# Program-order issue of all Sync-queue DMAs in the hybrid conv/attention layer kernel

A Trainium2 kernel in Tile, reviewed for correctness before it was run.

## The reference

~~~python
import math
import jax, jax.numpy as jnp
from jax import lax
import numpy as np
D_MODEL = 2048
BATCH = 1
SEQ = 2048
DEPTH = 1
D_MIX = D_MODEL
C_CONV = D_MIX // 2
HEAD_DIM = 64
N_HEADS = (D_MIX - C_CONV) // HEAD_DIM
N_KV = 2
GROUP = N_HEADS // N_KV
ATTN_W = N_HEADS * HEAD_DIM
KV_W = N_KV * HEAD_DIM
CONV_WIDTH = 31
WINDOW = 128
BLOCK = 128
LN_EPS = 1e-5
NEG_INF = -1e30
DEEPNORM_ALPHA = (2 * DEPTH) ** 0.25
DEEPNORM_BETA = (8 * DEPTH) ** -0.25
SPLIT_SIZES = (C_CONV, C_CONV, C_CONV, ATTN_W, KV_W, KV_W, ATTN_W)
D_IN = sum(SPLIT_SIZES)
SPLIT_POINTS = tuple(int(p) for p in np.cumsum(SPLIT_SIZES)[:-1])
kernel_name = "hybrid_conformer_conv_swa_sink_deepnorm"
def layer_norm(x, g, b):
    xf = x.astype(jnp.float32)
    mu = jnp.mean(xf, axis=-1, keepdims=True)
    var = jnp.mean(jnp.square(xf - mu), axis=-1, keepdims=True)
    y = (xf - mu) * lax.rsqrt(var + LN_EPS)
    return (y * g.astype(jnp.float32) + b.astype(jnp.float32)).astype(x.dtype)
def conformer_conv_branch(u_val, u_glu, conv_w, conv_b, ln_g, ln_b):
    h = u_val * jax.nn.sigmoid(u_glu)
    h = lax.conv_general_dilated(
        h, conv_w[:, None, :].astype(h.dtype), window_strides=(1,),
        padding=[(CONV_WIDTH - 1, 0)],
        dimension_numbers=("NWC", "WIO", "NWC"),
        feature_group_count=C_CONV) + conv_b
    h = layer_norm(h, ln_g, ln_b)
    return jax.nn.silu(h)
def swa_sink_attention(q, k, v, sinks):
    B, S, _ = q.shape
    nb = S // BLOCK
    q = q.reshape(B, nb, BLOCK, N_KV, GROUP, HEAD_DIM)
    k = k.reshape(B, nb, BLOCK, N_KV, HEAD_DIM)
    v = v.reshape(B, nb, BLOCK, N_KV, HEAD_DIM)
    pad = ((0, 0), (1, 0), (0, 0), (0, 0), (0, 0))
    kk = jnp.concatenate([jnp.pad(k, pad)[:, :-1], k], axis=2)
    vv = jnp.concatenate([jnp.pad(v, pad)[:, :-1], v], axis=2)
    scale = HEAD_DIM ** -0.5
    scores = jnp.einsum("bnqkgd,bnskd->bnkgqs", q, kk).astype(jnp.float32) * scale
    qi = jnp.arange(BLOCK)[:, None]
    si = jnp.arange(2 * BLOCK)[None, :]
    diff = qi + BLOCK - si
    band = (diff >= 0) & (diff < WINDOW)
    blk = jnp.arange(nb)[:, None, None]
    valid = band[None] & ((blk > 0) | (si >= BLOCK)[None])
    scores = jnp.where(valid[None, :, None, None], scores, NEG_INF)
    sink = sinks.astype(jnp.float32).reshape(1, 1, N_KV, GROUP, 1, 1)
    m = jnp.maximum(jnp.max(scores, axis=-1, keepdims=True), sink)
    p = jnp.exp(scores - m)
    denom = jnp.sum(p, axis=-1, keepdims=True) + jnp.exp(sink - m)
    probs = (p / denom).astype(vv.dtype)
    out = jnp.einsum("bnkgqs,bnskd->bnqkgd", probs, vv)
    return out.reshape(B, S, ATTN_W)
def hybrid_layer(x, w_in, b_in, conv_w, conv_b, conv_ln_g, conv_ln_b, sinks,
                 w_out, b_out, ln_g, ln_b):
    proj = jnp.einsum("bsd,de->bse", x, w_in) + b_in
    c_val, c_glu, c_gate, q, k, v, a_gate = jnp.split(proj, SPLIT_POINTS, axis=-1)
    y_conv = conformer_conv_branch(c_val, c_glu, conv_w, conv_b, conv_ln_g, conv_ln_b)
    y_conv = y_conv * jax.nn.silu(c_gate)
    y_attn = swa_sink_attention(q, k, v, sinks) * jax.nn.silu(a_gate)
    y = jnp.concatenate([y_conv, y_attn], axis=-1)
    y = jnp.einsum("bse,ed->bsd", y, w_out) + b_out
    return layer_norm(DEEPNORM_ALPHA * x + y, ln_g, ln_b)
def setup_inputs(seed: int = 0) -> dict:
    key = jax.random.key(seed)
    ks = jax.random.split(key, 12)
    f32 = jnp.float32
    x = jax.random.normal(ks[0], (BATCH, SEQ, D_MODEL), f32)
    w_in = jax.random.normal(ks[1], (DEPTH, D_MODEL, D_IN), f32) * D_MODEL ** -0.5
    b_in = jax.random.normal(ks[2], (DEPTH, D_IN), f32) * 0.02
    conv_w = jax.random.normal(ks[3], (DEPTH, CONV_WIDTH, C_CONV), f32) * CONV_WIDTH ** -0.5
    conv_b = jax.random.normal(ks[4], (DEPTH, C_CONV), f32) * 0.02
    conv_ln_g = 1.0 + 0.1 * jax.random.normal(ks[5], (DEPTH, C_CONV), f32)
    conv_ln_b = 0.02 * jax.random.normal(ks[6], (DEPTH, C_CONV), f32)
    sinks = 0.5 * jax.random.normal(ks[7], (DEPTH, N_HEADS), f32)
    w_out = (jax.random.normal(ks[8], (DEPTH, D_MIX, D_MODEL), f32)
             * D_MIX ** -0.5 * DEEPNORM_BETA)
    b_out = jax.random.normal(ks[9], (DEPTH, D_MODEL), f32) * 0.02
    ln_g = 1.0 + 0.1 * jax.random.normal(ks[10], (DEPTH, D_MODEL), f32)
    ln_b = 0.02 * jax.random.normal(ks[11], (DEPTH, D_MODEL), f32)
    return {"x": x, "w_in": w_in, "b_in": b_in, "conv_w": conv_w, "conv_b": conv_b,
            "conv_ln_g": conv_ln_g, "conv_ln_b": conv_ln_b, "sinks": sinks,
            "w_out": w_out, "b_out": b_out, "ln_g": ln_g, "ln_b": ln_b}
def reference(x, w_in, b_in, conv_w, conv_b, conv_ln_g, conv_ln_b, sinks,
              w_out, b_out, ln_g, ln_b):
    h = x
    for l in range(DEPTH):
        h = hybrid_layer(h, w_in[l], b_in[l], conv_w[l], conv_b[l], conv_ln_g[l],
                         conv_ln_b[l], sinks[l], w_out[l], b_out[l], ln_g[l], ln_b[l])
    return h
_drawn_inputs = setup_inputs
def setup_inputs(seed=0):
    import zlib
    import numpy as np
    out = dict(_drawn_inputs(seed))
    spreads = {}
    factors = {'b_in': 8.0,
     'conv_b': 8.0,
     'conv_ln_g': 3.658,
     'conv_ln_b': 8.0,
     'sinks': 8.0,
     'b_out': 3.325,
     'ln_b': 2.926}
    for name, (base, spread) in spreads.items():
        noise = np.random.default_rng([zlib.crc32(name.encode()), seed]).standard_normal(out[name].shape)
        drawn = base * np.exp(spread * noise) if base else spread * noise
        out[name] = __import__('jax').numpy.asarray(drawn.astype(out[name].dtype))
    for name, factor in factors.items():
        out[name] = (out[name] * factor).astype(out[name].dtype)
    return out
~~~

## The kernel before

This version passed the check below.

~~~python
from collections import deque
import concourse.bass as bass
import concourse.tile as tile
from concourse import mybir
from concourse.masks import make_identity, make_lower_triangular, make_upper_triangular
from concourse._compat import with_exitstack
F32 = mybir.dt.float32
F32R = mybir.dt.float32r
I32 = mybir.dt.int32
U32 = mybir.dt.uint32
AF = mybir.ActivationFunctionType
ALU = mybir.AluOpType
AX = mybir.AxisListType
P = 128
S = 2048
D = 2048
CC = 1024
NH = 16
HD = 64
TAPS = 31
EPS = 1e-5
ALPHA = 2.0 ** 0.25
NEG = -1e30
SC = 512
NCH = S // SC
NB = SC // P
KT = D // P
NSLOT = 69
PRODS = (1, 2, 6, 5, 3, 7, 4)
O_BIN, O_CW, O_CB, O_CG, O_CBE, O_SK = 0, 42, 42 + 248, 298, 306, 314
NCONST = 330
def col_tiles():
    order = [("k", 0), ("v", 0), ("cval", 0), ("cglu", 0)]
    for r, convs in enumerate(((1, 2), (3,), (4, 5), (6, 7))):
        order += [("ag", 2 * r), ("ag", 2 * r + 1), ("q", 2 * r), ("q", 2 * r + 1)]
        for j in convs:
            order += [("cval", j), ("cglu", j)]
    order += [("cgate", j) for j in range(8)]
    return order
@with_exitstack
def hybrid_layer_kernel(ctx, tc, x, xT, w_first, w_in, w_out, consts, b_out, ln_g, ln_b, out):
    nc = tc.nc
    V, A, G, T = nc.vector, nc.scalar, nc.gpsimd, nc.tensor
    ORDER = col_tiles()
    const = ctx.enter_context(tc.tile_pool(name="const", bufs=1))
    slots = ctx.enter_context(tc.tile_pool(name="slots", bufs=NSLOT))
    wraw = ctx.enter_context(tc.tile_pool(name="wraw", bufs=3))
    wspl = ctx.enter_context(tc.tile_pool(name="wspl", bufs=3))
    hpool = ctx.enter_context(tc.tile_pool(name="hpool", bufs=3))
    small = ctx.enter_context(tc.tile_pool(name="small", bufs=4))
    dram = ctx.enter_context(tc.tile_pool(name="dram", bufs=1, space=bass.MemoryType.DRAM))
    ps_acc = ctx.enter_context(tc.tile_pool(name="ps_acc", bufs=2, space=bass.MemoryType.PSUM))
    ps_cv = ctx.enter_context(tc.tile_pool(name="ps_cv", bufs=2, space=bass.MemoryType.PSUM))
    ps_sc = ctx.enter_context(tc.tile_pool(name="ps_sc", bufs=1, space=bass.MemoryType.PSUM))
    ps_pt = ctx.enter_context(tc.tile_pool(name="ps_pt", bufs=1, space=bass.MemoryType.PSUM))
    ps_pv = ctx.enter_context(tc.tile_pool(name="ps_pv", bufs=1, space=bass.MemoryType.PSUM))
    def slot(name, dt=F32):
        return slots.tile([P, 512], dt, tag="slot", name=name)
    def acc_bank(name):
        return ps_acc.tile([P, 512], F32, tag="acc", name=name)
    def cv_bank(name):
        return ps_cv.tile([P, 512], F32, tag="cv", name=name)
    def left_banks(name):
        return [f(f"{name}_{i}") for i, f in enumerate((acc_bank, acc_bank, cv_bank, cv_bank))]
    def score_banks(name):
        sc = ps_sc.tile([P, 2, 512], F32, tag="sc", name=f"{name}_s")
        return [sc[:, 0, :], sc[:, 1, :]]
    def right_banks(name):
        return score_banks(name) + [ps_pt.tile([P, 512], F32, tag="pt", name=f"{name}_t"),
                                    ps_pv.tile([P, 512], F32, tag="pv", name=f"{name}_v")]
    cst = const.tile([P, NCONST], F32, name="cst")
    ident = const.tile([P, P], F32, name="ident")
    make_identity(nc, ident)
    m_le = const.tile([P, P], F32, name="m_le")
    make_upper_triangular(nc, m_le, val=1.0, diag=True)
    m_gt = const.tile([P, P], F32, name="m_gt")
    make_lower_triangular(nc, m_gt, val=1.0, diag=False)
    m_jgt = const.tile([P, P], F32, name="m_jgt")
    make_upper_triangular(nc, m_jgt, val=1.0, diag=False)
    ones = const.tile([P, P], F32R, name="ones")
    G.memset(ones.bitcast(F32), 1.0 / CC)
    negc = const.tile([P, 1], F32, name="negc")
    G.memset(negc, NEG)
    carry = const.tile([P, 8, 30], F32, name="carry")
    G.memset(carry, 0.0)
    ks = [const.tile([P, 5 * P], F32R, name=f"ks{kv}") for kv in range(2)]
    kl = [const.tile([P, 5 * P], F32R, name=f"kl{kv}") for kv in range(2)]
    for t in ks:
        G.memset(t[:, 4 * P:5 * P].bitcast(F32), 0.0)
    for t in kl:
        G.memset(t.bitcast(F32), 0.0)
    vt = const.tile([P, 5, 2, P], F32R, name="vt")
    G.memset(vt.bitcast(F32), 0.0)
    def bc(t):
        return t.unsqueeze(1).broadcast_to([P, 4, P])
    def bin_col(t):
        return cst[:, O_BIN + t:O_BIN + t + 1]
    def copy(dst, src):
        A.activation(out=dst, in_=src, func=AF.Copy)
    def lo_part(eng, dst, src, hi):
        eng.tensor_tensor(out=dst, in0=src, in1=hi.bitcast(F32), op=ALU.subtract)
    def rsqrt_steps(v, y, tmp):
        st = [
            lambda: V.tensor_scalar(out=tmp.bitcast(I32), in0=v.bitcast(I32), scalar1=1, scalar2=None,
                                    op0=ALU.logical_shift_right),
            lambda: V.tensor_scalar(out=y.bitcast(I32), in0=tmp.bitcast(I32), scalar1=-1, scalar2=1597463007,
                                    op0=ALU.mult, op1=ALU.add),
        ]
        for _ in range(3):
            st += [
                lambda: V.tensor_tensor(out=tmp, in0=v, in1=y, op=ALU.mult),
                lambda: V.tensor_tensor(out=tmp, in0=tmp, in1=y, op=ALU.mult),
                lambda: V.tensor_scalar(out=tmp, in0=tmp, scalar1=-0.5, scalar2=1.5, op0=ALU.mult, op1=ALU.add),
                lambda: V.tensor_tensor(out=y, in0=y, in1=tmp, op=ALU.mult),
            ]
        return st
    def half_silu_parts(src, scale, bias, name):
        u, t = slot(name + "u"), slot(name + "t")
        A.activation(out=u, in_=src, func=AF.Identity, scale=scale, bias=bias)
        A.activation(out=t, in_=src, func=AF.Tanh, scale=scale, bias=bias)
        return u, t
    def silu_mul(dst, u, t):
        V.scalar_tensor_tensor(out=dst, in0=t, scalar=1.0, in1=u, op0=ALU.add, op1=ALU.mult)
    xraw = {}
    xs = {}
    yr = {}
    yraw = {}
    yc = {}
    bg = deque()
    later = []
    st = {}
    def run_bg(n):
        for _ in range(min(n, len(bg))):
            bg.popleft()()
    def run_all():
        run_bg(len(bg))
    half = const.tile([P, 42 + 16], F32, name="half")
    nsink = const.tile([P, 16], F32, name="nsink")
    def load_consts():
        nc.sync.dma_start(out=cst, in_=consts)
        V.tensor_scalar(out=half[:, 0:42], in0=cst[:, O_BIN:O_BIN + 42], scalar1=0.5, scalar2=None, op0=ALU.mult)
        V.tensor_scalar(out=half[:, 42:58], in0=cst[:, O_CG:O_CG + 16], scalar1=0.5, scalar2=None, op0=ALU.mult)
        V.tensor_scalar(out=nsink, in0=cst[:, O_SK:O_SK + 16], scalar1=-1.0, scalar2=None, op0=ALU.mult)
    def load_x(c, k):
        t = xraw[c, k] = slot(f"xr{c}_{k}")
        nc.sync.dma_start(out=t, in_=xT[c, k])
    def split_x(c, k):
        t = xraw.pop((c, k))
        hi, lo = slot(f"xh{c}_{k}", F32R), slot(f"xl{c}_{k}", F32R)
        copy(hi, t)
        lo_part(V, lo, t, hi)
        xs[c, k] = (hi, lo)
    def conv_steps(c, j, h):
        def wt(t):
            return cst[:, O_CW + j * TAPS + t:O_CW + j * TAPS + t + 1]
        r = {}
        def first():
            r[0] = cv_bank(f"cv0_{c}_{j}")
            V.tensor_scalar(out=r[0], in0=h[:, 0:SC], scalar1=wt(0), scalar2=cst[:, O_CB + j:O_CB + j + 1],
                            op0=ALU.mult, op1=ALU.add)
        def second():
            r[1] = cv_bank(f"cv1_{c}_{j}")
            V.tensor_scalar(out=r[1], in0=h[:, 1:1 + SC], scalar1=wt(1), scalar2=None, op0=ALU.mult)
        def tap(t):
            def f():
                a = r[t % 2]
                o = a
                if t == TAPS - 2:
                    o = r["tmp"] = slot(f"cvt_{c}_{j}")
                V.scalar_tensor_tensor(out=o, in0=h[:, t:t + SC], scalar=wt(t), in1=a, op0=ALU.mult, op1=ALU.add)
            return f
        def last():
            a = st["conv", j] = slot(f"conv{c}_{j}")
            V.tensor_tensor(out=a, in0=r["tmp"], in1=r[0], op=ALU.add)
            if j == 0:
                st["csum"] = a
            else:
                s = slot(f"csum{c}_{j}")
                G.tensor_tensor(out=s, in0=st["csum"], in1=a, op=ALU.add)
                st["csum"] = s
            if j == 7:
                split_sum("csplit", st["csum"], f"cs{c}")
        return [first, second] + [tap(t) for t in range(2, TAPS)] + [last]
    def split_sum(key, src, name):
        hi, lo = st[key] = slot(name + "h", F32R), slot(name + "l", F32R)
        copy(hi, src)
        lo_part(V, lo, src, hi)
    def mean_bcast(key, name):
        hi, lo = st.pop(key)
        ps = cv_bank(name)
        T.matmul(ps, ones, hi, start=True, stop=False)
        T.matmul(ps, ones, lo, start=False, stop=True)
        return ps
    def conv_mean(c):
        ps = mean_bcast("csplit", f"mu{c}")
        mu = slot(f"mus{c}")
        copy(mu, ps)
        def sub(j):
            def f():
                a = st["conv", j]
                V.tensor_tensor(out=a, in0=a, in1=mu, op=ALU.subtract)
                q = slot(f"sq{c}_{j}")
                A.activation(out=q, in_=a, func=AF.Square)
                if j == 0:
                    st["vsum"] = q
                else:
                    s = slot(f"vsum{c}_{j}")
                    G.tensor_tensor(out=s, in0=st["vsum"], in1=q, op=ALU.add)
                    st["vsum"] = s
                if j == 7:
                    split_sum("vsplit", st["vsum"], f"vs{c}")
            return f
        bg.extend(sub(j) for j in range(8))
    def conv_var(c):
        ps = mean_bcast("vsplit", f"var{c}")
        v, y, tmp = slot(f"v{c}"), slot(f"rstd{c}"), slot(f"nt{c}")
        V.tensor_scalar(out=v, in0=ps, scalar1=EPS, scalar2=None, op0=ALU.add)
        bg.extend(rsqrt_steps(v, y, tmp))
        def fin(j):
            def f():
                a = st["conv", j]
                V.tensor_tensor(out=a, in0=a, in1=y, op=ALU.mult)
                u, t = half_silu_parts(a, half[:, 42 + j:43 + j], half[:, 50 + j:51 + j], f"cn{c}_{j}")
                silu_mul(u, u, t)
                V.tensor_tensor(out=u, in0=u, in1=st["gate", j], op=ALU.mult)
                store_y(c, 8 + j, u)
            return f
        st["fins"] = [fin(j) for j in range(8)]
    def att_scores(c, r, b):
        sc = ps_sc.tile([P, 4, 256], F32, tag="sc", name=f"sc{c}_{r}_{b}")
        for kv in range(2):
            for i in range(2):
                qs = st["q", 2 * r + i][kv]
                o = sc[:, kv * 2 + i, :]
                T.matmul(o, qs[:, b * P:(b + 1) * P], ks[kv][:, b * P:b * P + 256], start=True, stop=False)
                T.matmul(o, qs[:, b * P:(b + 1) * P], kl[kv][:, b * P:b * P + 256], start=False, stop=True)
        pr = slot(f"pr{c}_{r}_{b}")
        p3 = pr.rearrange("p (u j) -> p u j", u=4)
        copy(p3, sc[:, :, P:256])
        if c == 0 and b == 0:
            V.copy_predicated(out=p3, mask=bc(m_jgt).bitcast(U32), data=negc.unsqueeze(2).broadcast_to([P, 4, P]))
        else:
            V.copy_predicated(out=p3, mask=bc(m_jgt).bitcast(U32), data=sc[:, :, 0:P])
        sm = small.tile([P, 5, 4], F32, tag="sm", name=f"sm{c}_{r}_{b}")
        V.tensor_reduce(out=sm[:, 0, :], in_=p3, op=ALU.max, axis=AX.X)
        V.scalar_tensor_tensor(out=sm[:, 1, :], in0=sm[:, 0, :], scalar=-(HD ** -0.5), in1=nsink[:, 4 * r:4 * r + 4],
                               op0=ALU.mult, op1=ALU.min)
        V.tensor_tensor(out=sm[:, 2, :], in0=sm[:, 1, :], in1=cst[:, O_SK + 4 * r:O_SK + 4 * r + 4], op=ALU.add)
        for u in range(4):
            A.activation(out=p3[:, u, :], in_=p3[:, u, :], func=AF.Exp, scale=HD ** -0.5, bias=sm[:, 1, u:u + 1],
                         accum_out=sm[:, 3, u:u + 1])
        A.activation(out=sm[:, 4, :], in_=sm[:, 2, :], func=AF.Exp)
        V.tensor_tensor(out=sm[:, 3, :], in0=sm[:, 3, :], in1=sm[:, 4, :], op=ALU.add)
        V.reciprocal(out=sm[:, 0, :], in_=sm[:, 3, :])
        V.tensor_tensor(out=p3, in0=p3, in1=sm[:, 0, :].unsqueeze(2).broadcast_to([P, 4, P]), op=ALU.mult)
        st["p", r, b] = pr
    def att_transpose(c, r, b):
        pr = st.pop(("p", r, b))
        pt = ps_pt.tile([P, 4, P], F32, tag="pt", name=f"pt{c}_{r}_{b}")
        for u in range(4):
            T.transpose(out=pt[:, u, :], in_=pr[:, u * P:(u + 1) * P], identity=ident)
        res = []
        for n, m in (("c", m_le), ("u", m_gt)):
            raw = slot(f"pm{n}{c}_{r}_{b}")
            hi, lo = slot(f"ph{n}{c}_{r}_{b}", F32R), slot(f"pl{n}{c}_{r}_{b}", F32R)
            V.tensor_tensor(out=raw.rearrange("p (u j) -> p u j", u=4), in0=pt, in1=bc(m), op=ALU.mult)
            copy(hi, raw)
            lo_part(G, lo, raw, hi)
            res.append((hi, lo))
        st["pm", r, b] = res
    def att_values(c, r, b):
        res = st.pop(("pm", r, b))
        pv = ps_pv.tile([P, 2, 256], F32, tag="pv", name=f"pv{c}_{r}_{b}")
        for kv in range(2):
            mv = slice(kv * 256, kv * 256 + 256)
            mm = []
            for n, (hi, lo) in enumerate(res):
                v = vt[:, b + 1 - n]
                mm.append((pv[:, kv, :], v[:, kv, :], hi[:, mv]))
                mm.append((pv[0:HD, kv, :], v[:, kv, 0:HD], lo[:, mv]))
            mm = [mm[0], mm[1], mm[3], mm[2]]
            for n, (o, l, m) in enumerate(mm):
                T.matmul(o, l, m, start=(n == 0), stop=(n == len(mm) - 1))
        o = small.tile([P, 2, P], F32, tag="o", name=f"o{c}_{r}_{b}")
        of = o.rearrange("p i q -> p (i q)")
        cols = slice(b * P, (b + 1) * P)
        for kv in range(2):
            rows, other = slice(kv * HD, (kv + 1) * HD), slice((1 - kv) * HD, (2 - kv) * HD)
            copy(of[rows], pv[other, kv, :])
            V.tensor_tensor(out=of[rows], in0=of[rows], in1=pv[rows, kv, :], op=ALU.add)
        for i in range(2):
            e = 2 * r + i
            if b == 0:
                yr[c, e] = slot(f"ya{c}_{e}")
            V.tensor_tensor(out=yr[c, e][:, cols], in0=o[:, i, :], in1=st["ag", e][:, cols], op=ALU.mult)
            if b == NB - 1:
                store_y(c, e, yr.pop((c, e)))
    def evac_in(c, t, kind, j, ps):
        b1, bh = bin_col(t), half[:, t:t + 1]
        if kind == "cval":
            u = st["u"] = slot(f"gu{c}_{j}")
            A.activation(out=u, in_=ps, func=AF.Identity, scale=0.5, bias=bh)
        elif kind == "cglu":
            g = slot(f"gt{c}_{j}")
            A.activation(out=g, in_=ps, func=AF.Tanh, scale=0.5, bias=bh)
            h = hpool.tile([P, SC + 30], F32, tag="h", name=f"h{c}_{j}")
            G.tensor_copy(out=h[:, 0:30], in_=carry[:, j, :])
            silu_mul(h[:, 30:30 + SC], st["u"], g)
            G.tensor_copy(out=carry[:, j, :], in_=h[:, SC:SC + 30])
            bg.extend(conv_steps(c, j, h))
        elif kind == "k":
            for t in (*ks, *kl):
                copy(t[:, 0:P], t[:, 4 * P:5 * P].bitcast(F32))
            for kv in range(2):
                rows = slice(kv * HD, (kv + 1) * HD)
                for dst in (rows, slice((1 - kv) * HD, (2 - kv) * HD)):
                    A.activation(out=ks[kv][dst, P:5 * P], in_=ps[rows], func=AF.Identity, bias=b1[rows])
                V.scalar_tensor_tensor(out=kl[kv][rows, P:5 * P], in0=ps[rows], scalar=b1[rows],
                                       in1=ks[kv][rows, P:5 * P].bitcast(F32), op0=ALU.add, op1=ALU.subtract)
        elif kind == "q":
            st["q", j] = [slot(f"q{kv}_{c}_{j}", F32R) for kv in range(2)]
            for kv in range(2):
                qs = st["q", j][kv]
                rows, other = slice(kv * HD, (kv + 1) * HD), slice((1 - kv) * HD, (2 - kv) * HD)
                A.activation(out=qs[rows], in_=ps[rows], func=AF.Identity, bias=b1[rows])
                V.scalar_tensor_tensor(out=qs[other], in0=ps[rows], scalar=b1[rows], in1=qs[rows].bitcast(F32),
                                       op0=ALU.add, op1=ALU.subtract)
        elif kind == "v":
            raw = slot(f"vraw{c}")
            A.activation(out=raw, in_=ps, func=AF.Identity, bias=b1)
            copy(vt[:, 0], vt[:, 4].bitcast(F32))
            pt = ps_pt.tile([P, 4, P], F32, tag="pt", name=f"vT{c}")
            for b in range(NB):
                T.transpose(out=pt[:, b, :], in_=raw[:, b * P:(b + 1) * P], identity=ident)
            for kv in range(2):
                src = pt[:, :, kv * HD:(kv + 1) * HD]
                hi, lo = vt[:, 1:5, kv, 0:HD], vt[:, 1:5, kv, HD:P]
                copy(hi, src)
                V.tensor_tensor(out=lo, in0=src, in1=hi.bitcast(F32), op=ALU.subtract)
        else:
            u, g = half_silu_parts(ps, 0.5, bh, f"{kind}{c}_{j}")
            silu_mul(u, u, g)
            st["ag" if kind == "ag" else "gate", j] = u
    def bcast_row(src, d, name):
        t = slot(name)
        nc.sync.dma_start(out=t, in_=src[d * 512:(d + 1) * 512].partition_broadcast(P))
        return t
    def load_xn(c, s, d):
        t = st["zx", c, s, d] = slot(f"xn{c}_{s}_{d}")
        r = c * SC + s * P
        nc.sync.dma_start(out=t, in_=x[r:r + P, d * 512:(d + 1) * 512])
    def scale_xn(c, s, d, bo):
        t = st["zx", c, s, d]
        V.scalar_tensor_tensor(out=t, in0=t, scalar=ALPHA, in1=bo, op0=ALU.mult, op1=ALU.add)
    def z_done(c, s, d, spill=False):
        z = st["z", c, s, d] = st.pop(("zx", c, s, d))
        if ("bn", c, s) not in st:
            st["bn", c, s] = small.tile([P, 4, 6], F32, tag="bn", name=f"bn{c}_{s}", bufs=16)
        V.bn_stats(out=st["bn", c, s][:, d, :], in_=z)
        if spill:
            t = zd[c, s, d] = dram.tile([P, 512], F32, tag=f"zd{c}_{s}_{d}", name=f"zd{c}_{s}_{d}")
            store_later(t, st.pop(("z", c, s, d)))
    def load_z(c, s, d):
        if (c, s, d) in zd:
            z = st["z", c, s, d] = slot(f"zl{c}_{s}_{d}")
            nc.sync.dma_start(out=z, in_=zd.pop((c, s, d)))
    def add(a, b):
        V.tensor_tensor(out=a, in0=a, in1=b, op=ALU.add)
    def evac_out(blk, i, dp, tp):
        ps = st["banks", dp][tp]
        c11, c12, c21, c22 = (2 * blk, tp, dp), (2 * blk, tp, dp + 2), (2 * blk + 1, tp, dp), (2 * blk + 1, tp, dp + 2)
        if i == 1:
            u = st["U", dp, tp] = slot(f"U{blk}_{dp}_{tp}")
            copy(u, ps)
            add(st["zx", *c11], ps)
        elif i == 2:
            add(st["zx", *c11], ps)
            z_done(*c11, spill=True)
        elif i == 6:
            add(st["U", dp, tp], ps)
            add(st["zx", *c12], st["U", dp, tp])
        elif i == 7:
            u = st.pop(("U", dp, tp))
            add(u, ps)
            add(st["zx", *c21], u)
            add(st["zx", *c22], u)
            z_done(*c22)
        elif i == 4:
            add(st["zx", *c21], ps)
            z_done(*c21)
        elif i == 5:
            add(st["zx", *c12], ps)
            add(st["zx", *c22], ps)
        else:
            add(st["zx", *c12], ps)
            z_done(*c12)
    NEW = {1: ((0, 0),), 6: ((0, 2),), 5: ((1, 2),), 7: ((1, 0),)}
    yd = {(c, e): dram.tile([P, 512], F32, tag=f"y{c}_{e}", name=f"yd{c}_{e}") for c in range(NCH) for e in range(16)}
    zd = {}
    def store_later(dst, src, wait=2):
        later.append((st["n"] + wait, lambda: nc.sync.dma_start(out=dst, in_=src)))
    def store_y(c, e, t):
        store_later(yd[c, e], t, 3)
    TAKES = {1: ((0, 0),), 2: ((0, 8),), 6: ((1, 0), (1, 8), (0, 0)), 7: ((0, 0), (1, 0)), 4: ((1, 8),),
             5: ((1, 0), (1, 8)), 3: ((0, 8), (0, 0))}
    def load_y(blk, i, k):
        r = yraw[blk, i, k] = []
        for h, e in TAKES[i]:
            t = slot(f"yr{blk}_{i}_{k}_{len(r)}")
            nc.sync.dma_start(out=t, in_=yd[2 * blk + h, e + k])
            r.append(t)
    def gen_y(blk, i, k):
        t, *more = yraw.pop((blk, i, k))
        ops = {6: (ALU.add, ALU.subtract), 7: (ALU.subtract,), 5: (ALU.add,), 3: (ALU.add, ALU.subtract)}.get(i, ())
        if i == 3:
            more.append(st.pop(("S", k)))
        for op, b in zip(ops, more):
            V.tensor_tensor(out=t, in0=t, in1=b, op=op)
        if i == 5:
            st["S", k] = t
        hi, lo = yc[blk, i, k] = slot(f"yh{blk}_{i}_{k}", F32R), slot(f"yl{blk}_{i}_{k}", F32R)
        copy(hi, t)
        lo_part(V, lo, t, hi)
    pieces = [(dp, p) for dp in range(2) for p in range(4)]
    tsum = {(i, *q): dram.tile([P, 1024], F32, tag=f"T{i}_{q}", name=f"T{i}_{q[0]}_{q[1]}")
            for i in (5, 6, 7, 4) for q in pieces}
    olo = {(i, *q): dram.tile([P, 1024], F32, tag=f"O{i}_{q}", name=f"O{i}_{q[0]}_{q[1]}")
           for i in range(1, 8) for q in pieces}
    wlo = [dram.tile([P, 1024], F32, tag=f"wlo{n}", name=f"wlo{n}") for n in range(84)]
    def tsum_load(dp, p, kk):
        w = slice(kk * 512, kk * 512 + 512)
        b = st["tb", dp, p, kk] = [slot(f"tb{dp}_{p}_{kk}_{n}") for n in range(4)]
        for t, (d, q) in zip(b, ((dp, p), (dp + 2, p), (dp, 4 + p), (dp + 2, 4 + p))):
            nc.sync.dma_start(out=t, in_=w_out[d, q][:, w])
    def tsum_part(dp, p, kk, i):
        w = slice(kk * 512, kk * 512 + 512)
        b11, b12, b21, b22 = st["tb", dp, p, kk]
        t = {1: b11, 2: b21, 3: b22, 5: b11, 7: b12, 6: b22, 4: b21}[i]
        ab = {5: (b12, b11), 7: (b22, b12), 6: (b22, b11), 4: (b21, b22)}.get(i)
        if ab:
            G.tensor_tensor(out=t, in0=ab[0], in1=ab[1], op=ALU.subtract)
            store_later(tsum[i, dp, p][:, w], t, 4)
        hi, lo = slot(f"th{dp}_{p}_{kk}_{i}", F32R), slot(f"tl{dp}_{p}_{kk}_{i}", F32R)
        copy(hi, t)
        lo_part(G, lo, t, hi)
        store_later(olo[i, dp, p][:, w], lo.bitcast(F32), 4)
        if i == 4:
            st.pop(("tb", dp, p, kk))
    def norm_small(c, ss):
        n = len(ss)
        mv = small.tile([P, 4, 2], F32, tag="mv", name=f"mv{c}_{ss[0]}")
        w = small.tile([P, 4, 4], F32, tag="w", name=f"w{c}_{ss[0]}")
        for k, s in enumerate(ss):
            V.bn_aggr(out=mv[:, k, :], in_=st["bn", c, s])
        V.tensor_scalar(out=w[:, 0, 0:n], in0=mv[:, 0:n, 1], scalar1=EPS, scalar2=None, op0=ALU.add)
        for f in rsqrt_steps(w[:, 0, 0:n], w[:, 1, 0:n], w[:, 2, 0:n]):
            f()
        V.scalar_tensor_tensor(out=w[:, 3, 0:n], in0=mv[:, 0:n, 0], scalar=-1.0, in1=w[:, 1, 0:n],
                               op0=ALU.mult, op1=ALU.mult)
        for k, s in enumerate(ss):
            st["nrm", s] = (w[:, 1, k:k + 1], w[:, 3, k:k + 1])
    def load_gb(c, d):
        st["g", d], st["b", d] = bcast_row(ln_g, d, f"g{c}_{d}"), bcast_row(ln_b, d, f"b{c}_{d}")
    def norm_unit(c, s, d):
        z = st["z", c, s, d]
        rstd, nmr = st["nrm", s]
        A.activation(out=z, in_=z, func=AF.Identity, scale=rstd, bias=nmr)
        V.tensor_tensor(out=z, in0=z, in1=st["g", d], op=ALU.mult)
        G.tensor_tensor(out=z, in0=z, in1=st["b", d], op=ALU.add)
    def store(c, s, d):
        r = c * SC + s * P
        nc.sync.dma_start(out=out[r:r + P, d * 512:(d + 1) * 512], in_=st.pop(("z", c, s, d)))
    def out_norm(c):
        units = [(d, s) for d in range(4) for s in range(4)]
        def first():
            norm_small(c, range(4))
            load_gb(c, 0)
            for d, s in units[:2]:
                load_z(c, s, d)
        def fin(n):
            def f():
                if n + 2 < 16:
                    d, s = units[n + 2]
                    load_z(c, s, d)
                if n < 16:
                    d, s = units[n]
                    if s == 0 and d < 3:
                        load_gb(c, d + 1)
                    norm_unit(c, s, d)
                if n >= 2:
                    d, s = units[n - 2]
                    store(c, s, d)
            return f
        return [first] + [fin(n) for n in range(18)]
    PER = 84
    steps = []
    for c in range(NCH):
        steps += [("first", c, p) for p in range(8)]
        steps += [("in", c, t, *ORDER[t], hf) for t in range(4, 38) for hf in range(2)]
        steps += [("last", c, p) for p in range(8)]
    OUT0 = len(steps)
    prods = [(blk, i) for blk in range(2) for i in PRODS]
    steps += [("out", blk, i, dp, p) for blk, i in prods for dp in range(2) for p in range(4)]
    TAIL = len(steps) - 4
    raws, splits, los = {}, {}, {}
    def w_src(n):
        s = steps[n]
        whole = slice(0, 1024)
        if s[0] == "first":
            return [(whole, w_first[s[2]])]
        if s[0] == "in":
            return [(whole, w_in[s[2] - 4, s[5]])]
        if s[0] == "last":
            p = s[2]
            return [(slice(t * 256, t * 256 + 256), w_in[34 + t, p // 4][:, p % 4 * 256:p % 4 * 256 + 256])
                    for t in range(4)]
        _, _, i, dp, p = s
        if i in (1, 2, 3):
            return [(whole, w_out[dp + (2 if i == 3 else 0), p + (0 if i == 1 else 4)])]
        return [(whole, tsum[i, dp, p])]
    def load_w(n, parts=1):
        if n >= len(steps) or n in raws or n > TAIL:
            return
        t = raws[n] = wraw.tile([P, 1024], F32, tag="raw", name=f"wr{n}")
        for cols, src in w_src(n):
            for i in range(parts):
                w = slice(i * 1024 // parts, (i + 1) * 1024 // parts) if parts > 1 else cols
                nc.sync.dma_start(out=t[:, w], in_=src[:, w] if parts > 1 else src)
                yield
    def lo_src(n):
        s = steps[n]
        return olo[s[2:]] if s[0] == "out" else wlo[n % PER]
    def load_lo(n):
        if PER <= n <= TAIL and n not in los:
            t = los[n] = wspl.tile([P, 1024], F32R, tag="wl", name=f"wl{n}")
            nc.sync.dma_start(out=t.bitcast(F32), in_=lo_src(n))
    def split_w(n, parts=1):
        if n > TAIL or n in splits:
            return
        t = raws[n]
        hi = wspl.tile([P, 1024], F32R, tag="wh", name=f"wh{n}")
        lo = los[n] if n >= PER else wspl.tile([P, 1024], F32R, tag="wl", name=f"wl{n}")
        for i in range(parts):
            w = slice(i * 1024 // parts, (i + 1) * 1024 // parts)
            copy(hi[:, w], t[:, w])
            if n < PER:
                lo_part(G if steps[n][0] != "first" else V, lo[:, w], t[:, w], hi[:, w])
        los[n] = lo
        splits[n] = ((hi[:, 0:512], hi[:, 512:1024]), (lo[:, 0:512], lo[:, 512:1024]))
    def tail_w(n):
        raw, hi, lo = ([slot(f"w{x}{n}_{i}", F32 if x == "r" else F32R) for i in range(2)] for x in "rhl")
        src, low = w_src(n)[0][1], lo_src(n)
        for i in range(2):
            w = slice(i * 512, i * 512 + 512)
            nc.sync.dma_start(out=raw[i], in_=src[:, w])
            nc.sync.dma_start(out=lo[i].bitcast(F32), in_=low[:, w])
        splits[n] = (hi, lo)
        st["tailw", n] = lambda: [copy(h, r) for h, r in zip(hi, raw)]
    att = {}
    def at(n, *what):
        att.setdefault(n, []).append(what)
    for c in range(NCH):
        base = c * PER
        for r in range(4):
            t0 = base + 2 * ORDER.index(("q", 2 * r + 1)) + 3
            gap = (4, 3, 4, 2)[r]
            for b in range(NB):
                for k, f in enumerate((att_scores, att_transpose, att_values)):
                    at(t0 + gap * b + (0, 3, 6)[k], f, c, r, b)
        at(base + 76, run_all)
        at(base + 78, conv_mean, c)
        at(base + 80, run_all)
        at(base + 82, conv_var, c)
        for p in range(8):
            for k in (2 * p, 2 * p + 1):
                if c + 1 < NCH:
                    at(base + 77 + p, load_x, c + 1, k)
                    at(base + 78 + p, split_x, c + 1, k)
                elif p < 4:
                    at(base + 78 + p, load_y, 0, PRODS[0], k)
                    at(base + 79 + p, gen_y, 0, PRODS[0], k)
    for j in range(16):
        job = (j // 8, j // 2 % 4, j % 2)
        n = PER + 10 + 14 * j
        at(n, tsum_load, *job)
        for k, i in enumerate((1, 2, 3, 5, 7, 6, 4)):
            at(n + 3 + k, tsum_part, *job, i)
    for m, (blk, i) in enumerate(prods[1:]):
        for k in range(8):
            at(OUT0 + 8 * m + k - (k > 0), load_y, blk, i, k)
            at(OUT0 + 8 * m + k, gen_y, blk, i, k)
    ps = None
    def mm3(o, lh, ll, mh, ml, start, stop):
        T.matmul(o, lh, mh, start=start, stop=False)
        T.matmul(o, lh, ml, start=False, stop=False)
        T.matmul(o, ll, mh, start=False, stop=stop)
    def out_mm(n, tps):
        _, blk, i, dp, p = steps[n]
        hi, lo = splits[n]
        for kk in range(2):
            yh, yl = yc[blk, i, 2 * p + kk]
            for tp in tps:
                cols = slice(tp * P, (tp + 1) * P)
                mm3(st["banks", dp][tp], yh[:, cols], yl[:, cols], hi[kk], lo[kk],
                    p == 0 and kk == 0, p == 3 and kk == 1)
    def tail_norm(c, s):
        mv = small.tile([P, 2], F32, tag="tmv", name=f"tmv{s}")
        w = small.tile([P, 4], F32, tag="tw", name=f"tw{s}")
        v, y, tmp, nmu = (w[:, k:k + 1] for k in range(4))
        mean = mv[:, 0:1]
        V.bn_aggr(out=mv, in_=st["bn", c, s])
        V.tensor_scalar(out=v, in0=mv[:, 1:2], scalar1=EPS, scalar2=None, op0=ALU.add)
        V.tensor_scalar(out=nmu, in0=mean, scalar1=-1.0, scalar2=None, op0=ALU.mult)
        for f in rsqrt_steps(v, y, tmp)[:2]:
            f()
        z = [st["z", c, s, d] for d in range(4)]
        for d in (2, 3):
            A.activation(out=z[d], in_=z[d], func=AF.Identity, bias=nmu)
            G.tensor_tensor(out=z[d], in0=z[d], in1=st["g", d], op=ALU.mult)
        V.scalar_tensor_tensor(out=tmp, in0=v, scalar=y, in1=y, op0=ALU.mult, op1=ALU.mult)
        V.tensor_scalar(out=nmu, in0=tmp, scalar1=0.375, scalar2=-1.25, op0=ALU.mult, op1=ALU.add)
        V.tensor_scalar(out=tmp, in0=tmp, scalar1=nmu, scalar2=1.875, op0=ALU.mult, op1=ALU.add)
        V.tensor_tensor(out=y, in0=y, in1=tmp, op=ALU.mult)
        V.scalar_tensor_tensor(out=tmp, in0=v, scalar=y, in1=y, op0=ALU.mult, op1=ALU.mult)
        V.tensor_scalar(out=tmp, in0=tmp, scalar1=-0.5, scalar2=1.5, op0=ALU.mult, op1=ALU.add)
        V.tensor_tensor(out=y, in0=y, in1=tmp, op=ALU.mult)
        for d in (0, 1):
            V.scalar_tensor_tensor(out=z[d], in0=z[d], scalar=mean, in1=st["g", d], op0=ALU.subtract, op1=ALU.mult)
        for d in (0, 1, 2):
            V.scalar_tensor_tensor(out=z[d], in0=z[d], scalar=y, in1=st["b", d], op0=ALU.mult, op1=ALU.add)
        A.activation(out=z[3], in_=z[3], func=AF.Identity, scale=y)
        G.tensor_tensor(out=z[3], in0=z[3], in1=st["b", 3], op=ALU.add)
        for d in range(4):
            store(c, s, d)
    w0 = load_w(0, 2)
    load_x(0, 0)
    next(w0)
    load_x(0, 1)
    list(w0)
    load_x(0, 2)
    load_x(0, 3)
    list(load_w(1))
    load_consts()
    split_x(0, 0)
    split_w(0, 2)
    split_x(0, 1)
    late = []
    for n, s in enumerate(steps):
        st["n"] = n
        c = s[1]
        for when, f in later:
            if when <= n:
                f()
        later[:] = [x for x in later if x[0] > n]
        if c == 0 and s[0] == "first":
            i = s[2]
            if i < 7:
                split_x(0, 2 * i + 2)
                split_w(n + 1)
                split_x(0, 2 * i + 3)
            if i < 6:
                load_x(0, 2 * i + 4)
                load_x(0, 2 * i + 5)
            list(load_w(n + 2))
            if i == 7:
                list(load_w(n + 3))
                split_w(n + 1)
                split_w(n + 2)
        else:
            list(load_w(n + 3))
            load_lo(n + 2)
            split_w(n + 2)
        if n < PER:
            store_later(wlo[n], los[n].bitcast(F32))
        for f, *args in att.get(n, []):
            f(*args)
        if s[0] in ("first", "last"):
            p = s[2]
            hi, lo = splits[n]
            if p == 0 and s[0] == "first":
                st["acc"] = [acc_bank(f"in{c}_{i}") for i in range(2)] + score_banks(f"in{c}")
            elif p == 0:
                st["acc"] = right_banks(f"in{c}l")
            for t in range(4):
                for kk in range(2):
                    k = 2 * p + kk
                    xh, xl = xs[c, k]
                    if s[0] == "first":
                        h, l = (w[kk][:, t * P:(t + 1) * P] for w in (hi, lo))
                    else:
                        h, l = (w[t // 2][:, t % 2 * 256 + kk * P:t % 2 * 256 + kk * P + P] for w in (hi, lo))
                    mm3(st["acc"][t], h, l, xh, xl, k == 0, k == KT - 1)
            if p == 7 and s[0] == "first":
                for t in (2, 3, 1, 0):
                    evac_in(c, t, *ORDER[t], st["acc"][t])
            elif p == 7:
                for t in range(4):
                    evac_in(c, 38 + t, *ORDER[38 + t], st["acc"][t])
                run_all()
                bg.extend(st["fins"])
            run_bg(2)
        elif s[0] == "in":
            _, c, t, kind, j, hf = s
            hi, lo = splits[n]
            if hf == 0:
                ps = acc_bank(f"in{c}_{t}")
            for k in range(8):
                xh, xl = xs[c, hf * 8 + k]
                cols = slice(k % 4 * P, (k % 4 + 1) * P)
                mm3(ps, hi[k // 4][:, cols], lo[k // 4][:, cols], xh, xl, hf == 0 and k == 0, hf == 1 and k == 7)
            if hf == 1:
                evac_in(c, t, kind, j, ps)
            run_bg(5)
        else:
            _, blk, i, dp, p = s
            if p == 0:
                st["banks", dp] = (left_banks if dp else right_banks)(f"out{blk}_{i}_{dp}")
            for h, d in NEW.get(i, ()):
                if p == 0:
                    st["bo", d] = bcast_row(b_out, dp + d, f"bo{blk}_{i}_{dp}_{d}")
                else:
                    scale_xn(2 * blk + h, p - 1, dp + d, st["bo", d])
                load_xn(2 * blk + h, p, dp + d)
            tail = n >= TAIL
            if not tail:
                out_mm(n, range(4))
            for f, *args in late:
                f(*args)
            late = []
            if p == 3 and not tail:
                late = [(scale_xn, 2 * blk + h, 3, dp + d, st["bo", d]) for h, d in NEW.get(i, ())]
                late += [(evac_out, blk, i, dp, tp) for tp in range(4)]
            if dp == 0 and p == 0:
                if i == 7:
                    bg.extend(out_norm(2 * blk))
                elif i == 1 and blk == 1:
                    bg.extend(out_norm(1))
            run_bg(2 if n % 4 == 0 or len(bg) > 18 else 1)
            if TAIL - 6 <= n < TAIL - 3:
                tail_w(n + 7)
            if TAIL - 3 <= n < TAIL:
                st["tailw", n + 4]()
                if n == TAIL - 1:
                    for d in range(4):
                        load_gb(3, d)
            if n == len(steps) - 1:
                run_all()
                for tp in range(4):
                    for m in range(TAIL, TAIL + 4):
                        out_mm(m, (tp,))
                    evac_out(blk, i, dp, tp)
                    tail_norm(3, tp)
        if n < TAIL:
            raws.pop(n, None)
            splits.pop(n, None)
            los.pop(n, None)
            if s[0] == "last":
                for kk in range(2):
                    xs.pop((c, 2 * s[2] + kk))
            elif s[0] == "out" and dp:
                for kk in range(2):
                    yc.pop((blk, i, 2 * p + kk))
    run_bg(len(bg))
    for _, f in later:
        f()
_ARRAYS = ["x", "xT", "w_first", "w_in", "w_out", "consts", "b_out", "ln_g", "ln_b"]
def _layout(i):
    import numpy as np
    x = i["x"][0]
    xT = x.T.reshape(KT, P, NCH, SC).transpose(2, 0, 1, 3)
    def head_pair(base, j):
        return list(range(base + 64 * j, base + 64 * j + 64)) + list(range(base + 64 * (j + 8), base + 64 * (j + 8) + 64))
    start = {"cval": 0, "cglu": 1024, "cgate": 2048, "k": 4096, "v": 4224}
    cols = []
    for kind, j in col_tiles():
        if kind in ("q", "ag"):
            cols += head_pair(3072 if kind == "q" else 4352, j)
        else:
            cols += list(range(start[kind] + P * j, start[kind] + P * (j + 1)))
    cols = np.array(cols)
    w = i["w_in"][0][:, cols]
    w_first = w[:, :4 * P].reshape(8, 2, P, 4, P).transpose(0, 2, 1, 3, 4).reshape(8, P, 1024)
    w_in = w[:, 4 * P:].reshape(2, 8, P, 38, P).transpose(3, 0, 2, 1, 4).reshape(38, 2, P, 1024)
    rows = []
    for j in range(8):
        rows += head_pair(CC, j)
    rows = np.array(rows + list(range(CC)))
    w_out = i["w_out"][0][rows].reshape(8, 2, P, 4, 512).transpose(3, 0, 2, 1, 4).reshape(4, 8, P, 1024)
    sinks = i["sinks"][0]
    order = [2 * r + p + 8 * kv for r in range(4) for kv in range(2) for p in range(2)]
    def per_channel(a):
        return a.reshape(8, P).T
    consts = np.concatenate([
        i["b_in"][0][cols].reshape(42, P).T,
        i["conv_w"][0].T.reshape(8, P, TAPS).transpose(1, 0, 2).reshape(P, 8 * TAPS),
        per_channel(i["conv_b"][0]), per_channel(i["conv_ln_g"][0]), per_channel(i["conv_ln_b"][0]),
        np.broadcast_to(sinks[order], (P, NH))], axis=1)
    return {"x": x, "xT": xT, "w_first": w_first, "w_in": w_in, "w_out": w_out, "consts": consts,
            "b_out": i["b_out"][0], "ln_g": i["ln_g"][0], "ln_b": i["ln_b"][0]}
def kernel(**inputs):
    import numpy as _np
    import concourse.bacc as _bacc
    import concourse.tile as _tile
    from concourse import mybir as _mybir
    from concourse.bass_utils import run_bass_kernel_spmd as _run
    data = _layout({k: _np.asarray(v) for k, v in inputs.items()})
    nc = _bacc.Bacc("TRN2", target_bir_lowering=False, num_devices=1)
    arrays, args = {}, []
    for name in _ARRAYS:
        a = _np.ascontiguousarray(data[name])
        arrays[f"in_{name}_dram"] = a
        args.append(nc.dram_tensor(f"in_{name}_dram", a.shape, _mybir.dt.from_np(a.dtype), kind="ExternalInput").ap())
    o = nc.dram_tensor("out_0_dram", (S, D), _mybir.dt.float32, kind="ExternalOutput").ap()
    with _tile.TileContext(nc) as tc:
        hybrid_layer_kernel(tc, *args, o)
    r = _run(nc, [arrays], core_ids=[0])
    return _np.asarray(r.results[0]["out_0_dram"]).reshape(1, S, D)
~~~

## The change

Every DMA on the Sync queue now goes through one helper, `dma`. The helper keeps the last issued DMA in `queue` and adds an ordering edge from the next one to it, so the scheduler keeps loads and stores in the order the code writes them. The code already places loads a few steps ahead and defers stores with `store_later`, so fixing the issue order should keep that hand-made prefetch plan intact. Arithmetic, tiles and buffer counts are unchanged.

~~~diff
--- before.py
+++ after.py
@@ -53,8 +53,15 @@
     ps_cv = ctx.enter_context(tc.tile_pool(name="ps_cv", bufs=2, space=bass.MemoryType.PSUM))
     ps_sc = ctx.enter_context(tc.tile_pool(name="ps_sc", bufs=1, space=bass.MemoryType.PSUM))
     ps_pt = ctx.enter_context(tc.tile_pool(name="ps_pt", bufs=1, space=bass.MemoryType.PSUM))
     ps_pv = ctx.enter_context(tc.tile_pool(name="ps_pv", bufs=1, space=bass.MemoryType.PSUM))
+    queue = []
+    def dma(out, in_):
+        if queue:
+            with tc.issue_after(queue.pop()):
+                queue.append(nc.sync.dma_start(out=out, in_=in_).ins)
+        else:
+            queue.append(nc.sync.dma_start(out=out, in_=in_).ins)
     def slot(name, dt=F32):
         return slots.tile([P, 512], dt, tag="slot", name=name)
     def acc_bank(name):
         return ps_acc.tile([P, 512], F32, tag="acc", name=name)
@@ -136,15 +143,15 @@
         run_bg(len(bg))
     half = const.tile([P, 42 + 16], F32, name="half")
     nsink = const.tile([P, 16], F32, name="nsink")
     def load_consts():
-        nc.sync.dma_start(out=cst, in_=consts)
+        dma(out=cst, in_=consts)
         V.tensor_scalar(out=half[:, 0:42], in0=cst[:, O_BIN:O_BIN + 42], scalar1=0.5, scalar2=None, op0=ALU.mult)
         V.tensor_scalar(out=half[:, 42:58], in0=cst[:, O_CG:O_CG + 16], scalar1=0.5, scalar2=None, op0=ALU.mult)
         V.tensor_scalar(out=nsink, in0=cst[:, O_SK:O_SK + 16], scalar1=-1.0, scalar2=None, op0=ALU.mult)
     def load_x(c, k):
         t = xraw[c, k] = slot(f"xr{c}_{k}")
-        nc.sync.dma_start(out=t, in_=xT[c, k])
+        dma(out=t, in_=xT[c, k])
     def split_x(c, k):
         t = xraw.pop((c, k))
         hi, lo = slot(f"xh{c}_{k}", F32R), slot(f"xl{c}_{k}", F32R)
         copy(hi, t)
@@ -342,14 +349,14 @@
             silu_mul(u, u, g)
             st["ag" if kind == "ag" else "gate", j] = u
     def bcast_row(src, d, name):
         t = slot(name)
-        nc.sync.dma_start(out=t, in_=src[d * 512:(d + 1) * 512].partition_broadcast(P))
+        dma(out=t, in_=src[d * 512:(d + 1) * 512].partition_broadcast(P))
         return t
     def load_xn(c, s, d):
         t = st["zx", c, s, d] = slot(f"xn{c}_{s}_{d}")
         r = c * SC + s * P
-        nc.sync.dma_start(out=t, in_=x[r:r + P, d * 512:(d + 1) * 512])
+        dma(out=t, in_=x[r:r + P, d * 512:(d + 1) * 512])
     def scale_xn(c, s, d, bo):
         t = st["zx", c, s, d]
         V.scalar_tensor_tensor(out=t, in0=t, scalar=ALPHA, in1=bo, op0=ALU.mult, op1=ALU.add)
     def z_done(c, s, d, spill=False):
@@ -362,9 +369,9 @@
             store_later(t, st.pop(("z", c, s, d)))
     def load_z(c, s, d):
         if (c, s, d) in zd:
             z = st["z", c, s, d] = slot(f"zl{c}_{s}_{d}")
-            nc.sync.dma_start(out=z, in_=zd.pop((c, s, d)))
+            dma(out=z, in_=zd.pop((c, s, d)))
     def add(a, b):
         V.tensor_tensor(out=a, in0=a, in1=b, op=ALU.add)
     def evac_out(blk, i, dp, tp):
         ps = st["banks", dp][tp]
@@ -397,18 +404,18 @@
     NEW = {1: ((0, 0),), 6: ((0, 2),), 5: ((1, 2),), 7: ((1, 0),)}
     yd = {(c, e): dram.tile([P, 512], F32, tag=f"y{c}_{e}", name=f"yd{c}_{e}") for c in range(NCH) for e in range(16)}
     zd = {}
     def store_later(dst, src, wait=2):
-        later.append((st["n"] + wait, lambda: nc.sync.dma_start(out=dst, in_=src)))
+        later.append((st["n"] + wait, lambda: dma(out=dst, in_=src)))
     def store_y(c, e, t):
         store_later(yd[c, e], t, 3)
     TAKES = {1: ((0, 0),), 2: ((0, 8),), 6: ((1, 0), (1, 8), (0, 0)), 7: ((0, 0), (1, 0)), 4: ((1, 8),),
              5: ((1, 0), (1, 8)), 3: ((0, 8), (0, 0))}
     def load_y(blk, i, k):
         r = yraw[blk, i, k] = []
         for h, e in TAKES[i]:
             t = slot(f"yr{blk}_{i}_{k}_{len(r)}")
-            nc.sync.dma_start(out=t, in_=yd[2 * blk + h, e + k])
+            dma(out=t, in_=yd[2 * blk + h, e + k])
             r.append(t)
     def gen_y(blk, i, k):
         t, *more = yraw.pop((blk, i, k))
         ops = {6: (ALU.add, ALU.subtract), 7: (ALU.subtract,), 5: (ALU.add,), 3: (ALU.add, ALU.subtract)}.get(i, ())
@@ -430,9 +437,9 @@
     def tsum_load(dp, p, kk):
         w = slice(kk * 512, kk * 512 + 512)
         b = st["tb", dp, p, kk] = [slot(f"tb{dp}_{p}_{kk}_{n}") for n in range(4)]
         for t, (d, q) in zip(b, ((dp, p), (dp + 2, p), (dp, 4 + p), (dp + 2, 4 + p))):
-            nc.sync.dma_start(out=t, in_=w_out[d, q][:, w])
+            dma(out=t, in_=w_out[d, q][:, w])
     def tsum_part(dp, p, kk, i):
         w = slice(kk * 512, kk * 512 + 512)
         b11, b12, b21, b22 = st["tb", dp, p, kk]
         t = {1: b11, 2: b21, 3: b22, 5: b11, 7: b12, 6: b22, 4: b21}[i]
@@ -468,9 +475,9 @@
         V.tensor_tensor(out=z, in0=z, in1=st["g", d], op=ALU.mult)
         G.tensor_tensor(out=z, in0=z, in1=st["b", d], op=ALU.add)
     def store(c, s, d):
         r = c * SC + s * P
-        nc.sync.dma_start(out=out[r:r + P, d * 512:(d + 1) * 512], in_=st.pop(("z", c, s, d)))
+        dma(out=out[r:r + P, d * 512:(d + 1) * 512], in_=st.pop(("z", c, s, d)))
     def out_norm(c):
         units = [(d, s) for d in range(4) for s in range(4)]
         def first():
             norm_small(c, range(4))
@@ -524,17 +531,17 @@
         t = raws[n] = wraw.tile([P, 1024], F32, tag="raw", name=f"wr{n}")
         for cols, src in w_src(n):
             for i in range(parts):
                 w = slice(i * 1024 // parts, (i + 1) * 1024 // parts) if parts > 1 else cols
-                nc.sync.dma_start(out=t[:, w], in_=src[:, w] if parts > 1 else src)
+                dma(out=t[:, w], in_=src[:, w] if parts > 1 else src)
                 yield
     def lo_src(n):
         s = steps[n]
         return olo[s[2:]] if s[0] == "out" else wlo[n % PER]
     def load_lo(n):
         if PER <= n <= TAIL and n not in los:
             t = los[n] = wspl.tile([P, 1024], F32R, tag="wl", name=f"wl{n}")
-            nc.sync.dma_start(out=t.bitcast(F32), in_=lo_src(n))
+            dma(out=t.bitcast(F32), in_=lo_src(n))
     def split_w(n, parts=1):
         if n > TAIL or n in splits:
             return
         t = raws[n]
@@ -551,10 +558,10 @@
         raw, hi, lo = ([slot(f"w{x}{n}_{i}", F32 if x == "r" else F32R) for i in range(2)] for x in "rhl")
         src, low = w_src(n)[0][1], lo_src(n)
         for i in range(2):
             w = slice(i * 512, i * 512 + 512)
-            nc.sync.dma_start(out=raw[i], in_=src[:, w])
-            nc.sync.dma_start(out=lo[i].bitcast(F32), in_=low[:, w])
+            dma(out=raw[i], in_=src[:, w])
+            dma(out=lo[i].bitcast(F32), in_=low[:, w])
         splits[n] = (hi, lo)
         st["tailw", n] = lambda: [copy(h, r) for h, r in zip(hi, raw)]
     att = {}
     def at(n, *what):
~~~

## The check

The check is the build for the chip, then a run in the instruction-level simulator with its race detector on. The run must end, and the outputs must be finite and agree with the reference within bounds. The ways it can end:

A. it passes
B. a data race: two accesses to the same memory (SBUF, PSUM or DRAM) that nothing orders, a PSUM bank conflict among them
C. a semaphore race: a wait that different increments can meet, or an increment or clear that is not ordered with a wait and can change what the wait sees
D. deadlock or hang: instructions wait on each other for ever, whether the build finds the cycle, the simulator stops, or the run times out
E. NaN or inf turns up in an output or on the way
F. wrong values: finite, but they differ from the reference by more than the check allows
G. a read of memory that was never written or still holds another tile's data, or an access out of bounds
H. the build refuses the kernel: no space, an operand or instruction that the hardware rules do not allow, or a check of the builder such as low-precision accumulation
I. the chip stops the program with an error

## The review, before the run

The helper adds only ordering edges. Shapes, dtypes, operands and matmul flags match the passing version, so values, NaN and operand legality carry over. The new risk is a buffer that could be freed only because the scheduler moved a later DMA ahead of an earlier one. The pools `slots`, `wraw` and `wspl` are therefore counted in program order.

**Data ordering.** The edge fixes issue order only. The Trainium skill (DMA: Bandwidth & Descriptors) says completion is not FIFO per issuing engine. Reads of `yd`, `zd`, `wlo`, `olo` and `tsum` still rest on Tile's tracked dependencies, which are unchanged. No new race.

**`slots`, 69 buffers.**
- Input phase, local step 61: `xs` 32, conv 6, csum 1, `ag` 4, `q` 4, `yr` 2, masked probabilities 4, `pr` 1, tsum about 9. That is about 63.
- Output phase, step 44 of `OUT0`: `yc` 26, raw 1, `U` 8, z tiles 8+8+5, `bo` 2, reloaded z 4, gain and bias 2. That is about 64.
- The tail, with `tail_w` and four `load_gb`, stays under 69.

All fit without reordering.

**`wraw`, 3 buffers.** `load_w(n + 3)` runs when only raw n+2 is unsplit. At the end of the first block three are live. It fits.

**`wh`, 3 buffers.** `split_w(n + 2)` at step n needs the buffer of n-1, whose matmuls came at step n-1. It fits.

**PSUM.** Banks are allocated and evacuated as before, and no DMA touches them.

**`wl`, 3 buffers.** A low-part tile of chunk 0 has two readers: the matmuls at its own step, and the store queued by `store_later(wlo[n], los[n].bitcast(F32))`. With `wait=2`, that store is emitted at the start of step n+2.

At step n, `split_w(n + 2)` wants a fourth buffer while n-1, n and n+1 are live. The store of n-1 is only written at step n+1.

For n+2 < 84 the first writer is a compute instruction, `lo_part(...)`. It can wait while the Sync chain goes on and issues the store one step later. The DMAs of step n do not depend on that write, so there is no cycle.

At n = 82 the first writer becomes a DMA. `load_lo(n + 2)` calls `load_lo(84)`, and `PER <= n` holds with `PER = 84`. It allocates `wl84` and writes it with `dma(out=t.bitcast(F32), in_=lo_src(n))`.

- `store_later` for 80 fires at the start of step 82, so `wl80` is released.
- `wl81`, `wl82` and `wl83` fill all three buffers. `wl83` was split at step 81.
- `wl84` therefore needs `wl81`.
- `wl81` cannot be released until its store issues. That store was queued at step 81 with due step 83.
- The chain puts the step-83 store after the step-82 load.

So load(`wl84`) waits for the buffer of `wl81`, that buffer waits for store(`wl81`), and the store waits through the chain for load(`wl84`). No other engine can break the cycle. `wl85` at step 83 against the store of `wl82`, due at step 84, has the same shape.

The previous version had no edge between the two DMAs, so the scheduler could hoist the ready store above the load. Three buffers were enough only because of that freedom. A store due one step after its tile's use, or a fourth `wl` buffer, would remove the cycle.

**API.** `.ins` on the return of `dma_start` is new here and unverified, which leaves a small chance of a build error. `queue.pop()` followed by `append` keeps exactly one predecessor, so every DMA is chained.

**Least trusted place:** the chunk 0 to chunk 1 border, `load_lo(n + 2)` against the deferred `wlo` stores with `wspl` at `bufs=3`. The scheduler should find no issuable instruction there and report a deadlock at build.

Chances: A 5%, B 1%, C 1%, D 88%, E 0.5%, F 1%, G 0.5%, H 2.5%, I 0.5%.

Forecast: D.

## The result

The version deadlocked.

~~~text
DeadlockException: Deadlock detected!
Tile h1_3_6479 (needed by I-6480, InstTensorCopy from kernel.py::314) is waiting for a slot of tag 'h' of pool 'hpool' (bufs=3); all of that tag's slots are held by h1_0_5071, h1_1_5592, h1_2_5811.
Tile wl84_4614 (needed by I-4615, InstDMACopy from kernel.py::61) is waiting for a slot of tag 'wl' of pool 'wspl' (bufs=3); all of that tag's slots are held by wl81_4449, wl82_4505, wl83_4572.
Tile in1_s_4773 (needed by I-4786, InstMatmult from kernel.py::601) is waiting for a slot of tag 'sc' of pool 'ps_sc' (bufs=1); all of that tag's slots are held by in0l_s_4318.
If the tiles on a line above must be live at the same time, raise bufs= for their tag or give some of them another tag.
  line 821, in kernel: with _tile.TileContext(nc) as tc:
~~~

## The repair

A later version passed the same check. Against the failing version:

~~~diff
--- before.py
+++ after.py
@@ -678,7 +678,7 @@
             load_lo(n + 2)
             split_w(n + 2)
         if n < PER:
-            store_later(wlo[n], los[n].bitcast(F32))
+            dma(out=wlo[n], in_=los[n].bitcast(F32))
         for f, *args in att.get(n, []):
             f(*args)
         if s[0] in ("first", "last"):
~~~

## Why

The change makes every Sync DMA keep its place in code order: `with tc.issue_after(queue.pop()):` ties each DMA to the one before it. One buffer of tag `wl` was released by a DMA that the code writes after the DMA needing that buffer.

**Code order at the chunk border.** With `PER = 84`, chunk 0 is steps 0 to 83. In step 81, `store_later(wlo[n], los[n].bitcast(F32))` queues the store of `wl81`. With `wait=2` it becomes due at step 83.

In step 82 the order is:
1. The due stores run, including that of `wl80`, which frees that buffer.
2. `list(load_w(n + 3))` loads raw weights.
3. `load_lo(n + 2)` calls `load_lo(84)`, the first `n` for which `PER <= n` holds. It writes `wl84` by DMA.

The store of `wl81` is written at the start of step 83, after that load.

**The cycle.** `wspl` has `bufs=3`, and `wl81`, `wl82` and `wl83` already hold the three buffers. The load of `wl84` waits for the buffer of `wl81`. `wl81` is not free until its store has run. The store stands behind the load in the DMA chain.

The tool reports this: `wl84_4614`, needed by an `InstDMACopy`, with the tag held by `wl81_4449, wl82_4505, wl83_4572`. The same collision would follow for `wl85` and `wl82` one step later. Before the change no edge tied the two DMAs, so the store could be issued first; that version passed.

Earlier steps escape because their `wl` tiles are first written by `lo_part`, a compute instruction outside the chain. The message names `wl84` as the stuck tile of tag `wl`, which agrees.

**The other two lines of the message follow from this one.**
- `in0l_s` is written from step 76 and evacuated in step 83; `in1_s` is wanted in step 84. The step 83 evacuation writes new tiles of tag `slot`. Step 82 also writes `load_x` for k = 10 and 11 of chunk 1, after `load_lo(84)`, so those DMAs are stuck. Tiles of one tag are first written in code order, so the evacuation's `slot` tiles cannot be written either, and the `sc` buffer stays held. This step is a reading of the code, not tested separately.
- `h1_0`, `h1_1` and `h1_2` are chunk 1 tiles. Their first write, `G.tensor_copy(out=h[:, 0:30], in_=carry[:, j, :])`, needs no chunk 1 DMA, so it can run ahead. Their bodies need projections that cannot start, so `h1_3` finds the tag full.

**The repair.** It replaces the deferred store by `dma(out=wlo[n], in_=los[n].bitcast(F32))` in step n. The store of `wl81` now precedes the load of `wl84` in the chain, and that of `wl82` precedes the load of `wl85`. The data is ready: in this region `split_w` fills `los[n]` two steps earlier. The other reader, the matmuls of step n, waits for no later DMA.

This is a cure: the backward dependency is gone, while the chain and all buffer counts stay. The `h` and `sc` tags were not touched and their waits vanished too, so neither was a cause.

**Not settled.** `wait=1` on this store, or a fourth `wl` buffer, should also break the cycle by the same count. Both are not run, and room for a fourth buffer is not shown. What the chain gains in time is not shown.

## On a chip

The build stops, so this version gives no program for the chip. If the same order were emitted, the load would wait ahead of the store that must free its buffer in the same Sync stream, and the kernel would hang; this rests on the code and on the Trainium skill (Debugging Trainium Hangs), which lists unsatisfiable dependencies or waits among the causes of kernel hangs.

## The review in hindsight

The review chose D and named the exact tile. The deciding step was to write down the due step of each deferred store beside the step of the load that wants its buffer: "That store was queued at step 81 with due step 83" and "The chain puts the step-83 store after the step-82 load". It also saw why steps before 82 escape: there the first writer of a `wl` tile is compute, outside the chain.

The message agrees in every detail given for `wl`: the waiter `wl84` and the three holders. The proposed cure, a store due one step earlier, was not run; by the count of steps it should break the same cycle as the repair that passed.

The review did not foresee the `sc` and `h` lines. Its remark that PSUM banks are "allocated and evacuated as before" is true of the code. It left out that a stalled DMA chain can hold back an evacuation through the first-write order of the `slot` tag. That did not affect the forecast.

## What to carry to other kernels

When a change forces the DMAs of one queue into code order, list for every pool tag the DMA that first writes a tile and any deferred DMA that still reads the tile whose buffer it takes. The reading DMA must come earlier in code, or the buffer count must cover the delay. Look hardest where a tag's first writer switches from a compute instruction to a DMA, such as the border between first-pass and reload trips. In a deadlock message with several lines, place each waiter and holder in code order: the earliest waiter can be the cause and the rest its consequences.
